# A change to a kernel

A Trainium2 kernel in raw Bass. Each change is traced through the code before it is run; then its result is given, and at the end why.

## The inputs

From the reference program:

~~~python
D_MODEL = 1024
BATCH = 1
SEQ = 256
DEPTH = 1
A_HEADS = 4
A_HEAD_DIM = 128
IDX_HEADS = 8
IDX_DIM = 64
TOPK_MAX = 256
B_HEADS = 4
B_KEY_DIM = 128
B_VAL_DIM = 128
B_CHUNK = 64
C_HEADS = 4
C_Q_RANK = 384
C_KV_RANK = 256
C_NOPE = 128
C_ROPE = 64
C_V = 128
ROPE_THETA = 10000.0
REL_BUCKETS = 32
REL_MAX_DIST = 128
D_FF = -(-8 * D_MODEL // (3 * 256)) * 256
QBLOCK = 128
EPS = 1e-6
N_BRANCH = 3
NEG_BIG = -1e30
LB_FLOOR = 1e-30
A_WIDTH = A_HEADS * A_HEAD_DIM
B_WIDTH = B_HEADS * B_VAL_DIM
C_WIDTH = C_HEADS * C_V
IN_SPLITS = (A_HEADS * A_HEAD_DIM, A_HEAD_DIM, A_HEAD_DIM,
             IDX_HEADS * IDX_DIM, IDX_DIM, IDX_HEADS,
             B_HEADS * B_KEY_DIM, B_HEADS * B_KEY_DIM,
             B_HEADS * B_VAL_DIM, B_HEADS * B_VAL_DIM,
             C_Q_RANK, C_KV_RANK, C_ROPE,
             N_BRANCH * D_MODEL)
IN_COLS = sum(IN_SPLITS)
PLE_DIM = 256
HEAD_DIM = 64
FOX_HEADS = 8
SB_HEADS = 8
FOX_WIDTH = FOX_HEADS * HEAD_DIM
D_FF_2 = 2816
def setup_inputs(seed=0):
    out = dict(first_inputs(seed))
    for name, value in second_inputs(seed + 1).items():
        if name != "x":
            out[name + "_2"] = value
    return out
def setup_inputs(seed=0):
    import zlib
    import numpy as np
    out = dict(_drawn_inputs(seed))
    spreads = {}
    factors = {'mla_q_norm': 8.0,
     'mla_kv_norm': 8.0,
     'hgrn_out_norm': 8.0,
     'attn_norm': 3.34,
     'ffn_norm': 5.05,
     'final_norm': 2.706,
     'ffn1_norm_2': 2.786,
     'forget_bias_2': 45.888,
     'q_norm_2': 8.0,
     'k_norm_2': 8.0,
     'ffn2_norm_2': 3.329,
     'ple_norm_2': 54.144}
    for name, (base, spread) in spreads.items():
        noise = np.random.default_rng([zlib.crc32(name.encode()), seed]).standard_normal(out[name].shape)
        drawn = base * np.exp(spread * noise) if base else spread * noise
        out[name] = __import__('jax').numpy.asarray(drawn.astype(out[name].dtype))
    for name, factor in factors.items():
        out[name] = (out[name] * factor).astype(out[name].dtype)
    return out
~~~

## The kernel

This version passes the check below. Parts that the changes do not touch are left out, as marked.

~~~python
from contextlib import ExitStack
import numpy as np
import concourse.bass as bass
from concourse import mybir
F32 = mybir.dt.float32
F32R = mybir.dt.float32r
I32 = mybir.dt.int32
ACT = mybir.ActivationFunctionType
ALU = mybir.AluOpType
AX = mybir.AxisListType
P = 128
T = 256
NT = T // P
D = 1024
KD = D // P
FF = 2816
KF = FF // P
A_H, B_H, C_H = 4, 4, 4
IDX_H, IDX_D = 8, 64
TOPK = 64
CHUNK = 64
# ... lines 22 to 29 left out
SLOT = 4 * FVL
HALF_SPLIT = 2
C_ID, C_ONE, C_ONE64, C_SWAP, C_CM, C_SCM, C_S01, C_TRI, C_LEV = 0, 128, 256, 384, 512, 768, 1024, 1280, 1536
LEVELS = (0, 1, 2, 4, 8, 16, 32, 64)
# ... lines 34 to 77 left out
def stream_plan():
    tiles, first = [], {}
    def add(name, n, cols, half):
        first[name] = len(tiles)
        tiles.extend((name, i, cols, half) for i in range(n))
# ... lines 83 to 109 left out
TILES, FIRST = stream_plan()
BLOCKS, ENDS = {}, {}
# ... lines 112 to 128 left out
        BLOCKS[name] = n
# ... lines 130 to 136 left out
def order_of_work():
    o, tile = [], [0]
    def tiles(n):
        for _ in range(n):
            o.append(("tile", tile[0]))
            tile[0] += 1
    def steps(*names):
        o.extend(("step", s) for s in names)
# ... lines 145 to 148 left out
    steps("norm0", "tables")
# ... lines 150 to 167 left out
    tiles(1); steps("mla_t1", "level_e7", "lev6")
    tiles(1); steps("mla_o", "level_e8", "lev7")
    tiles(1); steps("far")
# ... lines 171 to 177 stand in the diff
    steps("norm2", "norm3")
    phase("w_gu1", KF); phase("w_dn1", 16)
    steps("norm4")
# ... lines 181 to 185 left out
    tiles(1); steps("fox_t01", "fox_o0", "sb_s01")
    tiles(1); steps("fox_s10", "sb_t01", "sb_o0")
    tiles(1); steps("fox_t10", "fox_s11", "sb_s10")
# ... lines 189 to 195 stand in the diff
    steps("norm6", "split_p")
    tiles(5)
    assert tile[0] == len(TILES), tile
    return o
ORDER = order_of_work()
def area_turns(uses):
    taken = [s for kind, s in ORDER if kind == "step" and uses(s)]
    return {s: n for n, s in enumerate(taken)}
# ... lines 204 to 209 left out
TURN_A, TURN_T = area_turns(takes_a), area_turns(takes_t)
NORMS = [s for k, s in ORDER if s in [f"norm{i}" for i in range(7)]]
def build(nc, a, out_t):
    with ExitStack() as ctx:
        sems = {}
        def S(name):
            if name not in sems:
                sems[name] = ctx.enter_context(nc.semaphore(name))
            return sems[name]
# ... lines 219 to 227 left out
        hs = fixed("hs", (KD, 2 * T), F32R)
        raw = fixed("raw", (2, SLOT))
        whi = fixed("whi", (2, SLOT), F32R)
        wlo = fixed("wlo", (2, SLOT), F32R)
        tmp = fixed("tmp", (4, T))
# ... lines 233 to 236 left out
        sq = at("sq", (KD, T), hs_off)
# ... lines 238 to 240 left out
        def arena(name, off, shape, dt=F32):
            assert base + 4 * (off + int(np.prod(shape))) <= nc.sbuf_usable_end, name
            return at(name, shape, base + 4 * off, dt)
        ident = con[:, C_ID:C_ID + P]
        ones = con[:, C_ONE:C_ONE + P]
# ... lines 246 to 271 left out
        mixed1 = arena("mixed1", 12288, (KD, T))
# ... lines 273 to 305 left out
        nsq = arena("nsq", 24848, (3, T))
        nrm = arena("nrm", 25616, (T,))
        nval = arena("nval", 25872, (3, T))
# ... lines 309 to 314 stand in the diff
        sbuf = arena("sbuf", 12288, (2, T))
        hbuf = arena("hbuf", 12800, (2, T))
        dsum = arena("dsum", 13312, (2, T))
# ... lines 318 to 322 left out
        osplit2 = [arena(f"osplit2_{n}", 10240 + 2048 * i, (4, 2 * T), F32R) for i, n in enumerate(("fox", "sb"))]
        mixed2 = arena("mixed2", 14336, (KD, T))
# ... lines 325 to 349 left out
        acc = [ctx.enter_context(nc.psum_tensor(f"acc{i}", [P, 512], F32)) for i in range(4)]
        area_a = ctx.enter_context(nc.psum_tensor("area_a", [P, 4, T], F32))
        area_t = ctx.enter_context(nc.psum_tensor("area_t", [P, 4, T], F32))
# ... lines 353 to 356 left out
        def cols(h):
            return slice(64 * (h % 2), 64 * (h % 2) + 64)
# ... lines 359 to 361 left out
        def causal(tt, c0):
            return con[:, c0 + (P if tt == 0 else 0):c0 + T]
        def free_value(g):
            if g in DONE_AFTER:
                return "block_done", DONE_AFTER[g]
            return "part_done", PARTS.index(g) + 1
# ... lines 368 to 377 stand in the diff
            sp.dma_start(x[:], a["xT"].rearrange("k p t -> p k t")).then_inc(S("x_loaded"), 16)
            sp.dma_start(con[:], a["consts"]).then_inc(S("con_loaded"), 16)
            sp.dma_start(vec[:], a["vecs"]).then_inc(S("con_loaded"), 16)
            sp.dma_start(posi[:], a["pos"].partition_broadcast(P)).then_inc(S("con_loaded"), 16)
            sp.dma_start(post[:], a["pos"].rearrange("(i p) -> p i", p=P),
                         allow_slow_non_contiguous=True).then_inc(S("con_loaded"), 16)
            sp.dma_start(relb[:], a["rel_bias"].partition_broadcast(P)).then_inc(S("con_loaded"), 16)
            def load(src, slot, n, lo_needed):
                if lo_needed is not None:
                    sp.wait_ge(S("w_lo"), lo_needed)
                sp.dma_start(raw[:, slot, 0:n], src).then_inc(S(f"w_loaded{slot}"), 16)
            def load_run(name, count):
                g0 = FIRST[name]
# ... lines 391 to 395 left out
            for g, (name, i, n, _) in enumerate(TILES):
                if name[2:4] in ("gu", "dn"):
# ... lines 398 to 400 left out
                    if name == "w_gu0" and i == KF - 1:
                        sp.wait_ge(S("block_freed"), BLOCKS["gu0"] + 1)
                        sp.dma_start(fb[:], a["forget_bias"].partition_broadcast(P)).then_inc(S("fb_loaded"), 16)
                    if name == "w_gu2" and i == KF - 1:
                        sp.wait_ge(S("block_freed"), BLOCKS["gu2"] + 1)
# ... lines 406 to 413 left out
        def _(pe):
            def mm(out, w, m, start, stop):
                return nc.tensor.matmul(out, w, m, start=start, stop=stop, skip_group_check=True)
            def block_t(slot, c0, n_k, n, h, k0=0, first=True, last=True):
                bank = acc[n % 4]
                for k in range(n_k):
                    c = c0 + k * P
                    hi = (bank[:, :], whi[:, slot, c:c + P], h[:, k0 + k, :])
                    lo = (bank[:, 0:T], wlo[:, slot, c:c + P], h[:, k0 + k, 0:T])
                    begin, end = first and k == 0, last and k == n_k - 1
                    if end:
                        mm(*lo, False, False)
                        m = mm(*hi, begin, True)
                    else:
                        mm(*hi, begin, False)
                        m = mm(*lo, False, False)
                return m
            def block_n(slot, c0, pitch, width, n_k, n, h, tt, k0=0, first=True, last=True):
                out = acc[n % 4][:, 0:width]
                for k in range(n_k):
                    c = c0 + k * pitch
                    hi_t = h[:, k0 + k, P * tt:P * tt + P]
                    lo_t = h[:, k0 + k, T + P * tt:T + P * tt + P]
                    mm(out, hi_t, whi[:, slot, c:c + width], first and k == 0, False)
                    mm(out, hi_t, wlo[:, slot, c:c + width], False, False)
                    m = mm(out, lo_t, whi[:, slot, c:c + width], False, last and k == n_k - 1)
# ... lines 440 to 445 stand in the diff
            def mixer_split(name, branch):
                if (name, branch) == ("w_up1", 1):
                    pe.wait_ge(S("hgrn_split"), 1)
                else:
                    last = {"w_up1": ("dsa_o", None, "mla_o"), "w_up2": ("fox_o1", "sb_o1")}[name][branch]
                    pe.wait_ge(S("a_freed"), TURN_A[last] + 1)
            def tile(g):
                name, i, _, _ = TILES[g]
                slot = g % 2
                first_of = {"w_projT_a": (BLOCKS["kpe_ik"], 2), "w_projT_b": (BLOCKS["projT_b"], 2),
                            "w_projT_c": (BLOCKS["bq"], 2), "w_projT_d": (BLOCKS["bg"], 2),
# ... lines 457 to 463 stand in the diff
                        bank_free(n)
                        half_ready(g, b)
                        block_t(slot, b * KD * P, KD, n, hs).then_inc(S("block_done"), 1)
                elif name in ("w_up1", "w_up2"):
                    n0, src = (BLOCKS["up1"], osplit) if name == "w_up1" else (BLOCKS["up2"], osplit2)
                    if i % 2 == 0:
                        mixer_split(name, i // 2)
                    for b in range(4):
                        n = n0 + 4 * i + b
                        bank_free(n)
                        half_ready(g, b // 2)
                        block_t(slot, b * 4 * P, 4, n, src[i // 2]).then_inc(S("block_done"), 1)
                elif name == "w_avw":
                    n0 = BLOCKS["avw"]
                    bank_free(n0 + 1)
                    for half in range(2):
                        half_ready(g, half)
                        for tt in range(NT):
                            m = block_n(slot, half * 4 * AVW, AVW, AVW, 4, n0 + tt, hs, tt, 4 * half,
                                        half == 0, half == 1)
                            if half:
                                m.then_inc(S("block_done"), 1)
                elif name in ("w_bi", "w_sv"):
                    n0 = BLOCKS[name[2:]]
# ... lines 488 to 498 left out
                elif name == "w_fvl":
                    n0 = BLOCKS["fvl"]
# ... lines 501 to 513 left out
                elif name == "w_qb":
                    if i == 0:
                        pe.wait_ge(S("cq_split"), 3)
                    for b in range(3):
# ... lines 518 to 520 left out
                        block_t(slot, b * 3 * P, 3, n, cqs).then_inc(S("block_done"), 1)
                elif name == "w_kvb":
                    pe.wait_ge(S("ckv_split"), 2)
                    for b in range(4):
# ... lines 525 to 527 left out
                        block_t(slot, b * 2 * P, 2, n, ckvs).then_inc(S("block_done"), 1)
                    half_ready(g, 1)
                    for tt in range(NT):
                        n = BLOCKS["kv_c"] + 4 + tt
                        bank_free(n)
                        block_n(slot, 1024, 512, 512, 2, n, ckvs, tt).then_inc(S("block_done"), 1)
                elif name == "w_pp":
                    pe.wait_ge(S("p_split"), 2)
                    for b in range(KD):
                        n = BLOCKS["pgp"] + 8 + b
                        bank_free(n)
                        half_ready(g, b // 4)
                        block_t(slot, b * 2 * P, 2, n, ps).then_inc(S("block_done"), 1)
                else:
# ... lines 542 to 548 stand in the diff
                            pe.wait_ge(S("w_lo"), i * 4 + (2 * (g0 + j) + b + 1))
                            block_t((g0 + j) % 2, b * KD * P, KD, n0 + 2 * j + b, hs).then_inc(S("block_done"), 1)
            def down(f):
                g0, n0 = FIRST[f"w_dn{f}"], BLOCKS[f"dn{f}"]
                half = KF // 2
                pe.wait_ge(S("hid_lo"), KF * (f + 1))
                with pe.Fori(0, 2) as i:
                    for o in range(4):
                        n, g = n0 + o, g0 + 2 * o
                        pe.wait_ge(S("block_freed"), i * 4 + (n - 3))
                        for part in range(2):
                            pe.wait_ge(S("w_lo"), i * 16 + (2 * (g + part) + 1))
                            block_t((g + part) % 2, 0, 6, n, hid, half * part, part == 0, False)
                            pe.wait_ge(S("w_lo"), i * 16 + (2 * (g + part) + 2))
                            m = block_t((g + part) % 2, 6 * P, 5, n, hid, half * part + 6, False, part == 1)
                            m.then_inc(S("block_done" if part else "part_done"), 1)
            def have(*blocks):
                pe.wait_ge(S("block_freed"), max(blocks) + 1)
            def take(step):
                if step in TURN_A and TURN_A[step]:
                    pe.wait_ge(S("a_freed"), TURN_A[step])
                return area_a
            def take_t(step):
                if TURN_T[step]:
                    pe.wait_ge(S("t_freed"), TURN_T[step])
                return area_t
            flat = lambda v: v.rearrange("p a b -> p (a b)")
# ... lines 576 to 587 left out
            def transposes(step, probs, tt, tag, turn):
# ... lines 589 to 594 left out
                m.then_inc(S("t_full"), 1)
            def level(step):
                lv = int(step[3:])
                pe.wait_ge(S("level_e"), lv + 1)
                o = take(step) if step in TURN_A else take_t(step)
                for h in range(B_H):
                    for tt in range(NT):
                        at_ = slice(T * h + P * tt, T * h + P * tt + P)
                        if lv == 0:
                            w, m_ = hk[:, at_], flat(bq)[:, at_]
                        else:
                            w = m_ = he[lv % 2][:, at_]
                        m = mm(o[:, h, queries(tt)], w, m_, True, True)
# ... lines 608 to 624 stand in the diff
                    o = take(name)
                    for j in range(4):
                        h = 4 * hg + HEAD_OF_SLOT[j]
                        m = mm(o[:, j, 0:keys(tt)], iq[cols(h), h // 2, queries(tt)], ik[cols(h), 0:keys(tt)],
# ... lines 629 to 641 left out
                elif name in ("norm_cq", "norm_ckv"):
# ... lines 643 to 647 left out
                    m.then_inc(S("t_full"), 1)
# ... lines 649 to 774 left out
        def _(act):
            def fn(out, in_, f, **kw):
                return nc.scalar.activation(out, in_, f, **kw)
# ... lines 778 to 782 left out
            flat = lambda v: v.rearrange("p a b -> p (a b)")
            def split_high(g, half):
                if g >= len(TILES):
                    return
                _, _, n, mid = TILES[g]
                if half == 0:
                    act.wait_ge(S(f"w_loaded{g % 2}"), 16 * (g // 2 + 1))
                    if g >= 2:
                        s, v = free_value(g - 2)
# ... lines 792 to 801 stand in the diff
                           scale=RESIDUAL.get(n, (0, 1.0))[1]).then_inc(S("half_copied"), 1)
                split_high(g + 1, 1)
                if g == FIRST["w_pg"] + 3:
                    act.wait_ge(S("block_freed"), BLOCKS["pgp"] + 8)
# ... lines 806 to 855 stand in the diff
                    hs_high(name, "h_value", KD * HS_NORMS.index(name), lambda k: tmp[:, k % 4, :])
            def exps(tag, sc, p, tt, n):
                neg, sums, _ = softmax_columns(tag)
# ... lines 859 to 863 left out
            def turned(step, tag, tt, pt0, pt1):
                act.wait_ge(S("t_full"), TURN_T[step] + 1)
                t = flat(area_t)
# ... lines 867 to 870 left out
            def out_high(step, dst):
                act.wait_ge(S("a_full"), TURN_A[step] + 1)
                n = dst.shape[1]
                fn(dst, area_a[:, 0:n, :], ACT.Copy).then_inc(S("mix_hi"), 1)
# ... lines 875 to 880 left out
            def step(name):
# ... lines 882 to 900 left out
                elif name in ("norm_cq", "norm_ckv"):
                    q = name == "norm_cq"
                    n, src = (3, cq) if q else (2, ckv)
# ... lines 904 to 920 left out
                elif name == "decay":
# ... lines 922 to 934 left out
                    fn(hk[:], flat(bf[:, :, :]), ACT.Sigmoid, scale=-1.0).then_inc(S("key_sig"), 1)
# ... lines 936 to 940 left out
                elif name == "hgrn_n":
                    act.wait_ge(S("t_full"), TURN_T[name] + 1)
                    rms_factor(hx[1][:], flat(area_t), P, "t_freed")
                    act.wait_ge(S("block_freed"), BLOCKS["bg"] + 4)
                    fn(hx[0][:], flat(bg[:, :, :]), ACT.Silu).then_inc(S("hgrn_gate"), 1)
# ... lines 946 to 948 left out
                elif name == "hgrn_o":
                    act.wait_ge(S("a_full"), TURN_A[name] + 1)
                    fn(hx[0][:], flat(area_a), ACT.Square).then_inc(S("hgrn_squares"), 1)
                elif name == "gate_sigmoid1":
                    for b in range(3):
                        act.wait_ge(S("block_freed"), BLOCKS["gates1"] + 24)
                        v = flat(gates[:, 8 * b:8 * b + 8, :])
                        fn(v, v, ACT.Sigmoid).then_inc(S("gates_on"), 1)
                elif name == "gate_sigmoid2":
                    for b in range(2):
                        act.wait_ge(S("block_freed"), BLOCKS["gates2"] + 16)
                        v = flat(gates2[:, 8 * b:8 * b + 8, :])
                        fn(v, v, ACT.Sigmoid).then_inc(S("gates_on"), 1)
# ... lines 962 to 968 stand in the diff
                    act.wait_ge(S("block_freed"), BLOCKS["qk2"] + (4 if q else 8))
                    if not q:
                        act.wait_ge(S("fox_normed"), 1)
                    fn(n2sq[:, :, :], src, ACT.Square).then_inc(S("fox_squares"), 1)
                    act.wait_ge(S("t_full"), TURN_T[name] + 1)
                    rms_factor(flat(n2r[:, :, :]), flat(area_t), HD, "t_freed")
                elif name == "forget":
                    act.wait_ge(S("block_freed"), BLOCKS["fvl"] + 4)
                    link(fn(flog2[:], flat(flog[:, :, :]), ACT.Abs))
                    log1p_exp(flog2[:], "forget_log")
                    act.wait_ge(S("t_full"), TURN_T[name] + 1)
# ... lines 980 to 1001 left out
                    hg = int(name[-1])
                    out_high(name, osplit2[0 if name[0] == "f" else 1][:, 2 * hg:2 * hg + 2, 0:T])
# ... lines 1004 to 1010 stand in the diff
                if kind == "tile":
                    tile(what)
                elif kind == "step":
                    step(what)
# ... lines 1015 to 1019 left out
        def _(dve):
            v = nc.vector
            flat = lambda w: w.rearrange("p a b -> p (a b)")
# ... lines 1023 to 1027 left out
            def split_low(g, half):
                if g >= len(TILES):
                    return
                _, _, n, mid = TILES[g]
                dve.wait_ge(S("w_hi"), 2 * g + half + 1)
                c = slice(0, mid) if half == 0 else slice(mid, n)
                v.tensor_tensor(wlo[:, g % 2, c], raw[:, g % 2, c], whi[:, g % 2, c].bitcast(F32), ALU.subtract)\
                    .then_inc(S("w_lo"), 1)
            halves = [0]
            def read_block(n):
# ... lines 1038 to 1057 left out
                    v.tensor_tensor(SUM_DEST[n], bank, t, ALU.add).then_inc(S("block_freed"), 1)
                elif n - BLOCKS["avw"] in (0, 1):
                    tt = n - BLOCKS["avw"]
                    v.tensor_copy(av[:, tt, :], bank[:, 0:P])
                    v.tensor_copy(iw[:, tt, :], bank[:, P:AVW]).then_inc(S("block_freed"), 1)
                elif n - BLOCKS["fvl"] in (2, 3):
                    dve.wait_ge(S("fb_loaded"), 16)
                    v.tensor_tensor(flog[:, n - BLOCKS["fvl"] - 2, :], bank[:, 0:FOX_H], fb[:], ALU.add)\
                        .then_inc(S("block_freed"), 1)
                else:
                    for name, buf, first in (("bi", bi, 0), ("kv_c", vc, 4), ("fvl", fv, 0), ("sv", sv, 0)):
                        if n - BLOCKS[name] - first in (0, 1):
                            v.tensor_copy(buf[:, n - BLOCKS[name] - first, :], bank[:, :])\
                                .then_inc(S("block_freed"), 1)
# ... lines 1072 to 1074 left out
                if n >= BLOCKS["pgp"] + 8:
                    k = n - BLOCKS["pgp"] - 8
                    dve.wait_ge(S("ple_gate"), 1)
                    dve.wait_ge(S("block_freed"), n + 1)
                    link(v.tensor_tensor(pp[:, k % 2, :], pp[:, k % 2, :], pg[:, k, :], ALU.mult))
                    v.tensor_tensor(x[:, k, :], x[:, k, :], pp[:, k % 2, :], ALU.add).then_inc(S("out_ready"), 1)
            def tile(g):
                blocks = ENDING.get(g, [])
                split_low(g + 1, 0)
                for n in blocks[:len(blocks) // 2]:
                    read_block(n)
                split_low(g + 1, 1)
                for n in blocks[len(blocks) // 2:]:
                    read_block(n)
# ... lines 1089 to 1126 stand in the diff
            def norm(name):
                dve.wait_ge(S("t_freed"), TURN_T[name] + 1)
                link(v.reciprocal(xr[:], xr[:]))
                g = norm_of(name)
                for k in range(KD):
                    gain = vec[:, g + k:g + k + 1]
                    if name == "norm2":
                        v.scalar_tensor_tensor(x[:, k, :], x[:, k, :], gain, xr[:], ALU.mult, ALU.mult)\
                            .then_inc(S("x_normed"), 1)
# ... lines 1136 to 1205 left out
            def exponents(lv):
# ... lines 1207 to 1209 left out
                if lv < 8:
                    half = LEVELS[lv]
# ... lines 1212 to 1221 left out
                else:
                    b4 = hb[:].rearrange("p (h c j) -> p h c j", h=B_H, j=CHUNK)
                    e4 = e.rearrange("p (h c j) -> p h c j", h=B_H, j=CHUNK)
                    for c in range(2):
                        last = b4[:, :, c, CHUNK - 1:CHUNK].to_broadcast([P, B_H, CHUNK])
# ... lines 1227 to 1233 left out
                half = LEVELS[lv] if lv < 8 else P
# ... lines 1235 to 1239 left out
            def step(name):
# ... lines 1241 to 1260 left out
                elif name in ("norm_cq", "norm_ckv"):
                    q = name == "norm_cq"
                    n, src, out, g = (3, cq, cqs, VEC["mla_q_norm"]) if q else (2, ckv, ckvs, VEC["mla_kv_norm"])
# ... lines 1264 to 1302 left out
                elif name.startswith("lev"):
                    lv = int(name[3:])
                    in_a = name in TURN_A
                    dve.wait_ge(S("a_full" if in_a else "t_full"), (TURN_A if in_a else TURN_T)[name] + 1)
                    m = con[:, C_LEV + P * lv:C_LEV + P * (lv + 1)].bitcast(I32).unsqueeze(1)
                    out = h0[:, :, :].rearrange("p h (t n) -> p (h t) n", n=P)
                    src = (area_a if in_a else area_t)[:, :, :].rearrange("p h (t n) -> p (h t) n", n=P)
                    v.copy_predicated(out, m.to_broadcast([P, 8, P]), src)\
                        .then_inc(S("a_freed" if in_a else "t_freed"), 1)
                    dve.wait_ge(S("a_freed" if in_a else "t_freed"), (TURN_A if in_a else TURN_T)[name] + 1)
# ... lines 1313 to 1318 left out
                elif name == "hgrn_n":
                    dve.wait_ge(S("t_freed"), TURN_T[name] + 1)
                    g = VEC["hgrn_out"]
                    v.scalar_tensor_tensor(hx[2][:], flat(area_a), vec[:, g:g + 1], hx[1][:], ALU.mult, ALU.mult)\
# ... lines 1323 to 1325 left out
                    v.tensor_tensor(hx[2][:], hx[2][:], hx[0][:], ALU.mult).then_inc(S("hgrn_value"), 1)
                    dve.wait_ge(S("hgrn_hi"), 1)
                    v.tensor_tensor(osplit[1][:, :, T:2 * T], hx[2][:].rearrange("p (h n) -> p h n", h=4),
# ... lines 1329 to 1335 stand in the diff
                    src, g = (fq, VEC["q_norm"]) if q else (fk, VEC["k_norm"])
                    dve.wait_ge(S("t_freed"), TURN_T[name] + 1)
                    v.scalar_tensor_tensor(src, src, vec[:, g:g + 1], n2r[:, :, :], ALU.mult, ALU.mult)\
                        .then_inc(S("fox_normed"), 1)
                elif name == "forget":
                    dve.wait_ge(S("forget_log"), 1)
                    dve.wait_ge(S("block_freed"), BLOCKS["fvl"] + 4)
                    v.scalar_tensor_tensor(flat(flog[:, :, :]), flat(flog[:, :, :]), 0.0, flog2[:], ALU.min,
                                           ALU.subtract).then_inc(S("log_forget"), 1)
# ... lines 1345 to 1368 left out
            def tables():
# ... lines 1370 to 1383 left out
                src = ang
                for c in two_pi:
                    link(v.scalar_tensor_tensor(rest[:], turns[:], -c, src[:], ALU.mult, ALU.add))
                    src = rest
# ... lines 1388 to 1405 left out
            def decay():
# ... lines 1407 to 1423 left out
                for h in range(B_H):
                    s = slice(T * h, T * h + T)
                    base_, floor = st[:, 68 + h:69 + h], st[:, 64 + h:65 + h]
# ... lines 1427 to 1471 left out
        def _(pool):
            def gated_sums(up, gate, mixed, part, block0, blocks, branches, gates_before, mixed_before):
                for u in range(blocks):
# ... lines 1475 to 1477 left out
                    pool.wait_ge(S("block_freed"), block0 + u + 1)
                    g = gate[:, u, :]
                    if branch == 0:
                        nc.gpsimd.tensor_tensor(mixed[:, k, :], up[:, u % 4, :], g, ALU.mult)\
                            .then_inc(S("mixed"), 1)
                        continue
                    nc.gpsimd.tensor_tensor(part[:, u % 2, :], up[:, u % 4, :], g, ALU.mult)\
                        .then_inc(S("pool_step"), 1)
                    steps[0] += 1
                    pool.wait_ge(S("pool_step"), steps[0])
# ... lines 1488 to 1496 stand in the diff
    full[:, :n] = w
    return full.reshape(k // P, P, n_out, P).transpose(2, 1, 0, 3).reshape(n_out, P, (k // P) * P)
# ... lines 1499 to 1504 left out
def kernel(**inputs):
# ... lines 1506 to 1527 left out
    a["w_projT_a"] = grouped(tiled(proj, 6), 2)
# ... lines 1529 to 1542 left out
    a["w_out1"] = grouped(tiled(i["w_out"][0], 8), 2)
# ... lines 1544 to 1555 left out
    fq, fk, fv, fl, sq, sk, sv, gf, gs = np.split(w, np.cumsum(sizes)[:-1].tolist(), axis=1)
    a["w_qk2"] = grouped(tiled(cat(fq, fk, sq, sk), 16), 2)
# ... lines 1558 to 1561 left out
    a["w_out2"] = grouped(tiled(i["w_out_2"][0], 8), 2)
    a["w_pg"] = grouped(tiled(i["w_ple_gate_2"][0], 8), 2)
# ... lines 1564 to 1577 left out
~~~

## The check

Each version is built for the chip and then run in the instruction-level simulator with its race detector on. The run must end, and the outputs must be finite and agree with the reference within bounds. A version can fail by a data race, a semaphore race, a deadlock, NaN or inf, wrong values, a read of memory that it has not written, or a refusal by the build. The simulator fills memory that was never written with NaN and refuses most reads of bytes that still belong to an earlier tile.

## Change 1, to the kernel above

~~~diff
--- before.py
+++ after.py
@@ -171,7 +171,8 @@
     tiles(1); steps("hgrn_o")
     tiles(1); steps("hgrn_n")
     tiles(4); steps("gate_sigmoid1")
-    tiles(6); steps("split_mixed1")
+    tiles(5); steps("half_mixed1")
+    tiles(1); steps("split_mixed1")
     tiles(4)
     steps("norm1")
     phase("w_gu0", KF); phase("w_dn0", 16)
@@ -189,7 +190,8 @@
     tiles(1); steps("fox_t11", "fox_o1", "sb_t10")
     tiles(1); steps("sb_s11")
     tiles(2); steps("sb_t11", "sb_o1", "gate_sigmoid2")
-    tiles(4); steps("split_mixed2")
+    tiles(3); steps("half_mixed2")
+    tiles(1); steps("split_mixed2")
     tiles(4)
     steps("norm5")
     phase("w_gu2", KF); phase("w_dn2", 16)
@@ -309,6 +311,8 @@
         hx = [he[0], he[1], arena("hx2", 26896, (B_H * T,))]
         rotated = arena("rotated", 28448, (T,))
         resetc = arena("resetc", 23824, (B_H * T,))
+        sq_ring = arena("sq_ring", 19968, (2, T))
+        sq_sum = arena("sq_sum", 20480, (T,))
         hid = arena("hid", 0, (KF, 2 * T), F32R)
         gbuf = arena("gbuf", 11264, (2, T))
         ubuf = arena("ubuf", 11776, (2, T))
@@ -368,10 +372,15 @@
         def norm_of(step):
             return VEC[("attn_norm", "ffn_norm", "final_norm", "ffn1_norm", "mix_norm", "ffn2_norm",
                         "ple_norm")[NORMS.index(step)]]
-        X_READY = {"norm1": BLOCKS["out1"] + 8, "norm2": BLOCKS["dn0"] + 8, "norm4": BLOCKS["dn1"] + 8,
-                   "norm5": BLOCKS["out2"] + 8, "norm6": BLOCKS["dn2"] + 8}
+        SUMMED = {"norm1": "out1", "norm2": "dn0", "norm4": "dn1", "norm5": "out2", "norm6": "dn2"}
+        SUMMED_NORMS = list(SUMMED)
+        SQUARED = {BLOCKS[b] + k: (SUMMED_NORMS.index(n), k) for n, b in SUMMED.items() for k in range(KD)}
+        DIRECT_NORMS = ["norm0", "norm3"]
         HS_NORMS = [s for s in NORMS if s != "norm2"]
-        HS_WRITES = [s for k, s in ORDER if k == "step" and (s in HS_NORMS or s.startswith("split_mixed"))]
+        HS_WRITES = [s for k, s in ORDER if k == "step" and (s in HS_NORMS or s.endswith(("mixed1", "mixed2")))]
+        HS_STARTS = [s for s in HS_WRITES if not s.startswith("half")]
+        HS_BEFORE = {FIRST[n]: KD * i for i, n in enumerate(
+            ("w_projT_a", "w_out1", "w_gu0", "w_gu1", "w_qk2", "w_out2", "w_gu2", "w_pg"))}
         block = ctx.enter_context(nc.Block())
         @block.sync
         def _(sp):
@@ -440,6 +449,17 @@
                 return m
             def half_ready(g, half):
                 pe.wait_ge(S("w_lo"), 2 * g + half + 1)
+            def first_tile(g, n):
+                bank_free(n + 1)
+                half_ready(g, 1)
+                for k in range(KD):
+                    pe.wait_ge(S("hs_lo"), HS_BEFORE[g] + k + 1)
+                    for b in range(2):
+                        c = (b * KD + k) * P
+                        mm(acc[(n + b) % 4][:, :], whi[:, g % 2, c:c + P], hs[:, k, :], k == 0, False)
+                        m = mm(acc[(n + b) % 4][:, 0:T], wlo[:, g % 2, c:c + P], hs[:, k, 0:T], False, k == KD - 1)
+                        if k == KD - 1:
+                            m.then_inc(S("block_done"), 1)
             def bank_free(n):
                 if n >= 4:
                     pe.wait_ge(S("block_freed"), n - 3)
@@ -457,7 +477,9 @@
                             "w_gates1": (BLOCKS["gates1"], 2), "w_out1": (BLOCKS["out1"], 2),
                             "w_qk2": (BLOCKS["qk2"], 2), "w_gates2": (BLOCKS["gates2"], 2),
                             "w_out2": (BLOCKS["out2"], 2), "w_pg": (BLOCKS["pgp"], 2)}
-                if name in first_of:
+                if g in HS_BEFORE:
+                    first_tile(g, first_of[name][0])
+                elif name in first_of:
                     n0, per = first_of[name]
                     for b in range(per):
                         n = n0 + per * i + b
@@ -542,7 +564,12 @@
                     raise AssertionError(name)
             def gate_up(f):
                 g0, n0 = FIRST[f"w_gu{f}"], BLOCKS[f"gu{f}"]
-                with pe.Fori(0, KF // 2) as i:
+                first_tile(g0, n0)
+                for b in range(2):
+                    bank_free(n0 + 2 + b)
+                    half_ready(g0 + 1, b)
+                    block_t((g0 + 1) % 2, b * KD * P, KD, n0 + 2 + b, hs).then_inc(S("block_done"), 1)
+                with pe.Fori(1, KF // 2) as i:
                     for j in range(2):
                         for b in range(2):
                             pe.wait_ge(S("block_freed"), i * 4 + (n0 + 2 * j + b - 3))
@@ -608,17 +635,18 @@
                 m.then_inc(S("a_full" if step in TURN_A else "t_full"), 1)
             def step(name):
                 if name in NORMS:
-                    i = NORMS.index(name)
                     t = take_t(name)
-                    for k in range(KD):
-                        if k % 4 == 0:
-                            pe.wait_ge(S("squares"), 2 * i + k // 4 + 1)
-                        m = mm(t[:, 0, :], ones, sq[:, k, :], k == 0, k == KD - 1)
+                    if name in SUMMED:
+                        i = SUMMED_NORMS.index(name)
+                        pe.wait_ge(S("squares_added"), (KD - 2) * (i + 1))
+                        mm(t[:, 0, :], ones, sq_sum[:], True, False)
+                        pe.wait_ge(S("square"), KD * (i + 1))
+                        m = mm(t[:, 0, :], ones, sq_ring[:, (KD - 1) % 2, :], False, True)
+                    else:
+                        for k in range(KD):
+                            pe.wait_ge(S("direct_square"), KD * DIRECT_NORMS.index(name) + k + 1)
+                            m = mm(t[:, 0, :], ones, sq[:, k, :], k == 0, k == KD - 1)
                     m.then_inc(S("t_full"), 1)
-                    if name in HS_NORMS:
-                        pe.wait_ge(S("hs_lo"), KD * (HS_WRITES.index(name) + 1))
-                elif name.startswith("split_mixed"):
-                    pe.wait_ge(S("hs_lo"), KD * (HS_WRITES.index(name) + 1))
                 elif name.startswith("idx"):
                     tt, hg = int(name[3]), int(name[4])
                     have(BLOCKS["kpe_ik"] + 1, BLOCKS["iq"] + 3)
@@ -792,10 +820,20 @@
                         act.wait_ge(S(s), v)
                 c = slice(0, mid) if half == 0 else slice(mid, n)
                 fn(whi[:, g % 2, c], raw[:, g % 2, c], ACT.Copy).then_inc(S("w_hi"), 1)
+            def square(n):
+                i, k = SQUARED[n]
+                act.wait_ge(S("block_freed"), n + 1)
+                if k >= 2 or i:
+                    act.wait_ge(S("squares_added"), (KD - 2) * i + (max(k - 2, 1) if k >= 2 else 0))
+                if i and k < 2:
+                    act.wait_ge(S("t_full"), TURN_T[SUMMED_NORMS[i - 1]] + 1)
+                fn(sq_ring[:, k % 2, :], x[:, k, :], ACT.Square).then_inc(S("square"), 1)
             def tile(g):
                 split_high(g + 1, 0)
                 blocks = ENDING.get(g, [])
                 for n in blocks:
+                    if n in SQUARED and SQUARED[n][1]:
+                        square(n - 1)
                     if n in SUM_DEST or n in RESIDUAL:
                         act.wait_ge(S("block_done"), n + 1)
                         fn(tmp[:, n % 4, :], acc[n % 4][:, T:2 * T], ACT.Copy,
@@ -806,50 +844,54 @@
                     fn(flat(pg[:, :, :]), flat(pg[:, :, :]), ACT.Sigmoid).then_inc(S("ple_gate"), 1)
             def gate_up(f):
                 g0, n0 = FIRST[f"w_gu{f}"], BLOCKS[f"gu{f}"]
-                def body(t, j):
-                    g, n, u = t + g0, t * 2 + n0, t + KF * f
-                    c1, c2 = slice(0, KD * P), slice(KD * P, 2 * KD * P)
-                    if isinstance(t, int) and t == KF - 1:
-                        split_high(g + 1, 0)
-                    else:
+                def split_next(t, j, half):
+                    if isinstance(t, int):
+                        split_high(g0 + t + 1, half)
+                        return
+                    c = slice(half * KD * P, (half + 1) * KD * P)
+                    if half == 0:
                         act.wait_ge(S(f"w_loaded{1 - j}"), (t - j) * 8 + (16 * ((g0 + j + 1) // 2) + 16))
-                        act.wait_ge(S("block_done"), n)
-                        fn(whi[:, 1 - j, c1], raw[:, 1 - j, c1], ACT.Copy).then_inc(S("w_hi"), 1)
-                    for b in range(2):
-                        act.wait_ge(S("block_done"), n + (b + 1))
-                        k = (n0 + 2 * j + b) % 4
-                        fn(tmp[:, k, :], acc[k][:, T:2 * T], ACT.Copy).then_inc(S("half_copied"), 1)
-                    if isinstance(t, int) and t == KF - 1:
-                        split_high(g + 1, 1)
-                    else:
-                        fn(whi[:, 1 - j, c2], raw[:, 1 - j, c2], ACT.Copy).then_inc(S("w_hi"), 1)
-                    act.wait_ge(S("block_freed"), n + 1)
-                    fn(sbuf[:, j, :], gbuf[:, j, :], ACT.Silu).then_inc(S("silu"), 1)
-                    act.wait_ge(S("hid_value"), u + 1)
-                    fn(hid[:, t, 0:T], hbuf[:, j, :], ACT.Copy).then_inc(S("hid_hi"), 1)
+                    fn(whi[:, 1 - j, c], raw[:, 1 - j, c], ACT.Copy).then_inc(S("w_hi"), 1)
+                def copy_half(t, j, b):
+                    k = (n0 + 2 * j + b) % 4
+                    act.wait_ge(S("block_done"), t * 2 + (n0 + b + 1))
+                    fn(tmp[:, k, :], acc[k][:, T:2 * T], ACT.Copy).then_inc(S("half_copied"), 1)
+                def body(t, j, first=False, last=False):
+                    if not first:
+                        act.wait_ge(S("block_freed"), t * 2 + (n0 - 1))
+                        fn(sbuf[:, 1 - j, :], gbuf[:, 1 - j, :], ACT.Silu).then_inc(S("silu"), 1)
+                        copy_half(t - 1, 1 - j, 1)
+                    if not last:
+                        split_next(t, j, 0)
+                        split_next(t, j, 1)
+                    if not first:
+                        act.wait_ge(S("hid_value"), t + KF * f)
+                        fn(hid[:, t - 1, 0:T], hbuf[:, 1 - j, :], ACT.Copy).then_inc(S("hid_hi"), 1)
+                    if not last:
+                        copy_half(t, j, 0)
+                body(0, 0, first=True)
                 with act.Fori(0, KF // 2 - 1) as i:
-                    body(i * 2, 0)
                     body(i * 2 + 1, 1)
-                body(KF - 2, 0)
+                    body(i * 2 + 2, 0)
                 body(KF - 1, 1)
+                body(KF, 0, last=True)
             def down(f):
                 for g in range(FIRST[f"w_dn{f}"], FIRST[f"w_dn{f}"] + 16):
                     tile(g)
-            def hs_high(name, value_sem, value_base, src):
-                for k in range(KD):
+            def hs_high(name, value_sem, value_base, src, chunks=range(KD)):
+                for k in chunks:
                     act.wait_ge(S(value_sem), value_base + k + 1)
                     fn(hs[:, k, 0:T], src(k), ACT.Copy).then_inc(S("hs_hi"), 1)
             def norm(name):
-                i = NORMS.index(name)
-                if name == "norm0":
-                    act.wait_ge(S("x_loaded"), 16)
-                elif name == "norm3":
-                    act.wait_ge(S("x_normed"), KD)
+                if name in SUMMED:
+                    square(BLOCKS[SUMMED[name]] + KD - 1)
                 else:
-                    act.wait_ge(S("block_freed"), X_READY[name])
-                for k in (0, 4):
-                    fn(flat(sq[:, k:k + 4, :]), flat(x[:, k:k + 4, :]), ACT.Square).then_inc(S("squares"), 1)
-                act.wait_ge(S("eps_set"), 1)
+                    if name == "norm0":
+                        act.wait_ge(S("x_loaded"), 16)
+                    for k in range(KD):
+                        if name == "norm3":
+                            act.wait_ge(S("x_normed"), k + 1)
+                        fn(sq[:, k, :], x[:, k, :], ACT.Square).then_inc(S("direct_square"), 1)
                 act.wait_ge(S("t_full"), TURN_T[name] + 1)
                 fn(xr[:], area_t[:, 0, :], ACT.Sqrt, scale=1.0 / D, bias=epsb[:, 0:1]).then_inc(S("t_freed"), 1)
                 if name in HS_NORMS:
@@ -962,7 +1004,11 @@
                 elif name.startswith("split_mixed"):
                     base_ = 16 if name[-1] == "1" else 24 + 8
                     m = mixed1 if name[-1] == "1" else mixed2
-                    hs_high(name, "mixed", base_, lambda k: m[:, k, :])
+                    hs_high(name, "mixed", base_, lambda k: m[:, k, :], range(4, KD))
+                elif name.startswith("half_mixed"):
+                    base_ = 16 if name[-1] == "1" else 24 + 8
+                    m = mixed1 if name[-1] == "1" else mixed2
+                    hs_high(name, "mixed", base_, lambda k: m[:, k, :], range(4))
                 elif name in ("norm_fq", "norm_fk"):
                     q = name == "norm_fq"
                     src = fq if q else fk
@@ -1004,7 +1050,7 @@
                 elif name == "split_p":
                     act.wait_ge(S("p_loaded"), 16)
                     fn(ps[:, :, 0:T], praw[:, :, :], ACT.Copy).then_inc(S("p_hi"), 1)
-            act.wait_ge(S("con_loaded"), 16 * 5)
+            act.wait_ge(S("eps_set"), 1)
             split_high(0, 0)
             split_high(0, 1)
             for kind, what in ORDER:
@@ -1089,38 +1135,47 @@
             def gate_up(f):
                 g0, n0 = FIRST[f"w_gu{f}"], BLOCKS[f"gu{f}"]
                 c0 = halves[0]
-                def body(t, j):
-                    g, n, u = t + g0, t * 2 + n0, t + KF * f
-                    for b in range(2):
-                        c = slice(b * KD * P, (b + 1) * KD * P)
-                        k = (n0 + 2 * j + b) % 4
-                        if isinstance(t, int) and t == KF - 1:
-                            split_low(g + 1, b)
-                        else:
-                            dve.wait_ge(S("w_hi"), g * 2 + (b + 3))
-                            v.tensor_tensor(wlo[:, 1 - j, c], raw[:, 1 - j, c], whi[:, 1 - j, c].bitcast(F32),
-                                            ALU.subtract).then_inc(S("w_lo"), 1)
-                        dve.wait_ge(S("half_copied"), t * 2 + (c0 + b + 1))
-                        v.tensor_tensor((gbuf, ubuf)[b][:, j, :], acc[k][:, 0:T], tmp[:, k, :], ALU.add)\
-                            .then_inc(S("block_freed"), 1)
-                    dve.wait_ge(S("silu"), u + 1)
-                    dve.wait_ge(S("block_freed"), n + 2)
-                    v.tensor_tensor(hbuf[:, j, :], sbuf[:, j, :], ubuf[:, j, :], ALU.mult)\
-                        .then_inc(S("hid_value"), 1)
-                    dve.wait_ge(S("hid_hi"), u + 1)
-                    v.tensor_tensor(hid[:, t, T:2 * T], hbuf[:, j, :], hid[:, t, 0:T].bitcast(F32), ALU.subtract)\
-                        .then_inc(S("hid_lo"), 1)
+                def split_next(t, j, half):
+                    if isinstance(t, int):
+                        split_low(g0 + t + 1, half)
+                        return
+                    c = slice(half * KD * P, (half + 1) * KD * P)
+                    dve.wait_ge(S("w_hi"), t * 2 + (2 * g0 + half + 3))
+                    v.tensor_tensor(wlo[:, 1 - j, c], raw[:, 1 - j, c], whi[:, 1 - j, c].bitcast(F32),
+                                    ALU.subtract).then_inc(S("w_lo"), 1)
+                def sum_halves(t, j, b):
+                    k = (n0 + 2 * j + b) % 4
+                    dve.wait_ge(S("half_copied"), t * 2 + (c0 + b + 1))
+                    v.tensor_tensor((gbuf, ubuf)[b][:, j, :], acc[k][:, 0:T], tmp[:, k, :], ALU.add)\
+                        .then_inc(S("block_freed"), 1)
+                def body(t, j, first=False, last=False):
+                    if not first:
+                        sum_halves(t - 1, 1 - j, 1)
+                        dve.wait_ge(S("silu"), t + KF * f)
+                        dve.wait_ge(S("block_freed"), t * 2 + n0)
+                        v.tensor_tensor(hbuf[:, 1 - j, :], sbuf[:, 1 - j, :], ubuf[:, 1 - j, :], ALU.mult)\
+                            .then_inc(S("hid_value"), 1)
+                    if not last:
+                        split_next(t, j, 0)
+                        split_next(t, j, 1)
+                    if not first:
+                        dve.wait_ge(S("hid_hi"), t + KF * f)
+                        v.tensor_tensor(hid[:, t - 1, T:2 * T], hbuf[:, 1 - j, :], hid[:, t - 1, 0:T].bitcast(F32),
+                                        ALU.subtract).then_inc(S("hid_lo"), 1)
+                    if not last:
+                        sum_halves(t, j, 0)
+                body(0, 0, first=True)
                 with dve.Fori(0, KF // 2 - 1) as i:
-                    body(i * 2, 0)
                     body(i * 2 + 1, 1)
-                body(KF - 2, 0)
+                    body(i * 2 + 2, 0)
                 body(KF - 1, 1)
+                body(KF, 0, last=True)
                 halves[0] += 2 * KF
             def down(f):
                 for g in range(FIRST[f"w_dn{f}"], FIRST[f"w_dn{f}"] + 16):
                     tile(g)
             def hs_low(name, k, src):
-                base_ = KD * HS_WRITES.index(name)
+                base_ = KD * HS_STARTS.index(name.replace("half", "split"))
                 dve.wait_ge(S("hs_hi"), base_ + k + 1)
                 v.tensor_tensor(hs[:, k, T:2 * T], src, hs[:, k, 0:T].bitcast(F32), ALU.subtract)\
                     .then_inc(S("hs_lo"), 1)
@@ -1329,7 +1384,11 @@
                                     osplit[1][:, :, 0:T].bitcast(F32), ALU.subtract).then_inc(S("hgrn_split"), 1)
                 elif name.startswith("split_mixed"):
                     m = mixed1 if name[-1] == "1" else mixed2
-                    for k in range(KD):
+                    for k in range(4, KD):
+                        hs_low(name, k, m[:, k, :])
+                elif name.startswith("half_mixed"):
+                    m = mixed1 if name[-1] == "1" else mixed2
+                    for k in range(4):
                         hs_low(name, k, m[:, k, :])
                 elif name in ("norm_fq", "norm_fk"):
                     q = name == "norm_fq"
@@ -1488,9 +1547,23 @@
                     pool.wait_ge(S("mixed"), mixed_before + u - KD + 1)
                     nc.gpsimd.tensor_tensor(mixed[:, k, :], mixed[:, k, :], part[:, u % 2, :], ALU.add)\
                         .then_inc(S("mixed"), 1)
+            def sum_squares(i):
+                if i:
+                    pool.wait_ge(S("t_full"), TURN_T[SUMMED_NORMS[i - 1]] + 1)
+                for k in range(1, KD - 1):
+                    pool.wait_ge(S("square"), KD * i + k + 1)
+                    if k > 1:
+                        pool.wait_ge(S("squares_added"), (KD - 2) * i + k - 1)
+                    before = sq_ring[:, 0, :] if k == 1 else sq_sum[:]
+                    nc.gpsimd.tensor_tensor(sq_sum[:], before, sq_ring[:, k % 2, :], ALU.add)\
+                        .then_inc(S("squares_added"), 1)
             steps = [0]
             gated_sums(up1, gates, mixed1, gated1, BLOCKS["up1"], 24, 3, 0, 0)
+            for i in range(3):
+                sum_squares(i)
             gated_sums(up2, gates2, mixed2, gated2, BLOCKS["up2"], 16, 2, 3, 24)
+            for i in range(3, 5):
+                sum_squares(i)
 def tiled(w, n_out):
     k, n = w.shape
     full = np.zeros((k, n_out * P), w.dtype)
~~~

### Trace

1. Hunks in order.
   - ORDER: `half_mixed1/2` steps go in one tile before `split_mixed1/2`.
   - Arena: `sq_ring` (words 19968 to 20480) and `sq_sum` (20480 to 20736).
   - Tables: `SUMMED`, `SQUARED`, `HS_STARTS`, `HS_BEFORE`.
   - PE: `first_tile` interleaves two banks and waits `hs_lo` per chunk. The first two gate/up tiles are peeled, norms use `sq_sum`, and the `hs_lo` waits in steps go.
   - ACT: `square(n)`, a skewed `gate_up`, per-chunk squares, half/split steps, and an initial wait on `eps_set` instead of `con_loaded`.
   - DVE: skewed `gate_up`, `hs_low` base, half/split.
   - Pool: `sum_squares`.

2. hs counts. `HS_STARTS` is norm0, split_mixed1, norm1, norm3, norm4, split_mixed2, norm5, norm6. `HS_BEFORE` lists w_projT_a, w_out1, w_gu0, w_gu1, w_qk2, w_out2, w_gu2, w_pg with 0, 8, ..., 56. The eight pair one to one in program order. Half does chunks 0 to 3 and split 4 to 7 on the base from `name.replace("half", "split")`, so `hs_hi` and `hs_lo` still rise by 8 per fill.

3. Is the mixed value final at the half step? For up1, 5 tiles give blocks 0 to 19; branch 2 with k=0..3 is blocks 16 to 19. ACT waits 16+k+1, at most 20, and Pool reaches 20 from those blocks. For up2, 3 tiles give blocks 0 to 11; ACT waits 32+k+1, at most 36, and 24+12=36. DVE has read those blocks before its own half step, so no cycle forms. Could PE still read old hs? ACT earlier waited `block_freed` for all 24 (or 16) gate blocks, the last hs readers. Closed.

4. `first_tile`. `bank_free(n + 1)` and `half_ready(g, 1)` cover both banks and both halves. At k=0 the hi matmul starts the whole bank with start True; lo adds to columns 0 to 255. At k=7 hi runs with stop False, then lo with stop True on half the bank. Does the open right half matter? The Trainium skill's PSUM page says `last_mm` has no observable effect, and `skip_group_check=True` is passed. Matmuls complete in program order by the TensorE page, so the increment on lo also covers hi. The two groups lie in different banks, so neither start clears the other. The weight column `(b*KD+k)*P` equals `block_t`'s.

5. The removed `hs_lo` waits also protected `tmp` and `xr`: DVE reads both while filling hs. ACT next writes `tmp` after `block_done` of the first block, and that increment comes after the `hs_lo` wait for chunk 7. `xr` is rewritten later still. For norm2 to norm3, PE needs all 8 `direct_square`, which need `x_normed` 8, so DVE has finished with `xr`. `sq` aliases hs only for norm0 and norm3; hs is written after `t_full`.

6. Ring of squares, i=0. k=0 and k=1 write slots 0 and 1. k=2 overwrites slot 0 and waits for 1 add; Pool's first add (k=1) reads both slots. k=3 overwrites slot 1 and also waits 1. k=4 waits 2, consumed by the add of square 2. k=7 overwrites square 5 and waits 5 = the add at k=5. Pool makes 6 adds, k=1..6, matching `KD - 2`. PE waits 6 adds and 8 squares, then reads `sq_sum` and slot 1. For i=1, k=0 waits 6 adds and the previous norm's `t_full`; Pool waits the same `t_full` before rewriting `sq_sum`. Its successive adds wait on its own semaphore. All operands are F32 in SBUF, legal for GpSimd.

7. Can `square` deadlock against the split order? For out1 a tile ends two blocks, n and n+1. ACT squares block n before copying n+1, needing `block_freed` n+1. DVE reads n after `split_low(g+1,0)`, already fed by ACT, and before `split_low(g+1,1)`. For dn tiles one block ends per two tiles, and the squared block was read in an earlier tile. Block 7 is squared inside the norm, after the tile loop. Pool order is up1, sums 0 to 2 (norm1, norm2, norm4), up2, sums 3 and 4, agreeing with ORDER.

8. Skewed gate/up on ACT. t=0: splits of g0+1 and copy of gate 0. t=1: waits `block_freed` n0+1, Silu of slot 0, copy of up 0 at `block_done` n0+2, then split of g0+2 into slot 0. Its wait is 16*((g0+2)//2)+16, the right load for even g0. The dropped explicit `block_done` wait for the old whi is met by the copy before it. t=2 gives 16 + 16*((g0+1)//2) + 16, tile g0+3. Loop bodies cover t=1..20, then 21, where `split_high(g0+22)` starts down, then 22 finishes hid row 21 at `block_done` n0+44.

9. DVE mirror. t=1: `half_copied` c0+2, `silu` 1, `block_freed` n0+2 (its own increment), then `hid_value` 1; split wait 2*g0+5+half is tile g0+2; `hid_hi` 1; then gate 1 at c0+3. At t=22 hid_lo reaches 22. ACT's chain (gate freed, Silu, copy, hid) and DVE's chain (sum, silu, product, split, hid_lo) only look back. gbuf slot j is rewritten after `silu` of t-1; sbuf slot is rewritten by ACT after `hid_value` of an older row; tmp reuse is guarded by PE's `block_freed` wait four blocks back. PE's peeled tiles plus `Fori(1, 11)` give 22 tiles, with unchanged formulas inside.

10. `eps_set`: the DVE lines that set it are left out, so whether it implies `con_loaded` is not shown. The ACT reads printed around norm0 need only `epsb` and x, each awaited. Other ACT reads of constants are not visible.

11. Overlap of words 19968 to 20736: the whole arena map is left out. Printed neighbours (hid, gbuf to dsum, mixed1, mixed2) end by 16384, and resetc starts at 23824. Readers of earlier gated data are done, since ACT waited mixed 24 (or 40) before out1 or out2. Later writers in phase two follow norm4's `t_freed`.

12. Weighing: no printed line yields a fault. The riskiest new access is the slot reuse in `sq_ring`, closed by `max(k - 2, 1)` and the previous norm's `t_full`. The remaining doubts are the unseen arena neighbours and the unseen `eps_set` producer. The forecast is a pass.

Verdict before the run: it passes the check (chance of passing: 77 in 100).

### Result

The version passed the check.

## Why change 1 passed

A near version failed with a data race:

~~~text
RaceCondition: Single-core race (core 0)
WRITE(sq_ring_130) without proper synchronization with prior op READ(sq_ring_130) which is Pool instruction #46, but this WRITE is only synchronized with Pool instructions through #45.
Prior Instruction I-9193 :  PL TensorTensor wait:S[square]>=2 out=[dt.float32@sq_sum_131_set:[[256, 128], [1, 256]]] in=[dt.float32@sq_ring_130_set:[[512, 128], [1, 256]], dt.float32@sq_ring_130_set+256:[[512, 128], [1, 256]]] op=AluOpType.add  update:S[squares_added]++1
[cut]
~~~

From that version to this one:

~~~diff
--- before.py
+++ after.py
@@ -825,5 +825,5 @@
                 act.wait_ge(S("block_freed"), n + 1)
                 if k >= 2 or i:
-                    act.wait_ge(S("squares_added"), (KD - 2) * i + max(k - 2, 0))
+                    act.wait_ge(S("squares_added"), (KD - 2) * i + (max(k - 2, 1) if k >= 2 else 0))
                 if i and k < 2:
                     act.wait_ge(S("t_full"), TURN_T[SUMMED_NORMS[i - 1]] + 1)
~~~

The most fragile place is the two-slot `sq_ring`. ACT writes chunk k into `sq_ring[:, k % 2, :]`. Pool's first addition, at k = 1, reads both slots: `before = sq_ring[:, 0, :] if k == 1 else sq_sum[:]`, plus slot 1. ACT's square of chunk 2 rewrites slot 0, so it must follow that addition. Here it waits for `(KD - 2) * i + (max(k - 2, 1) if k >= 2 else 0)`, which is 1 for i = 0, k = 2. The values for k = 3 to 7 are 1, 2, 3, 4, 5, each the addition that last read the slot.

The near version had `max(k - 2, 0)`, which is 0 at k = 2 for i = 0, so its wait ordered nothing after the first addition. Its message fits: the Pool reader waits `S[square]>=2`, takes `sq_ring_130_set` and `sq_ring_130_set+256`, and is the k = 1 addition of the first norm. The write is named only as WRITE(sq_ring_130); by the counts it is likely the k = 2 square.

For i > 0, chunks 0 and 1 also wait for the previous norm's `t_full`, which covers PE's read of slot 1 and of `sq_sum`. The rule, that a slot which another engine reads may be rewritten only once the writing engine is synchronized with its last reader (here by a wait on that addition's increment), comes from the message and the code.

The trace in hindsight. The forecast was right, and step 6 decided it: it ran the ring with real counts, and step 12 named `max(k - 2, 1)`, the very term the near version lacks.

Step 11 says "the whole arena map is left out". That is false: many entries are printed, among them `nsq` at 24848, `hx2` at 26896 and `osplit2` from 10240, and the step itself lists several. Only part is missing.

The numbers recounted in steps 2, 3, 6, 8 and 9 hold. Step 10 rested on the left-out producer of `eps_set`, and step 11 on left-out arena lines and on unseen readers and writers. The pass settles both doubts for the simulator; nothing was run on a chip.

To carry over. When a change adds a small ring between two engines, find for each rewrite of a slot the last reader, and count the semaphore value after it. Check especially a first consumer that reads both slots at once.
